# A change to a kernel

A Trainium2 kernel in raw Bass. Each change is traced through the code before it is run; then its result is given, and at the end why.

## The inputs

From the reference program:

~~~python
D_MODEL = 1024
BATCH = 1
SEQ = 256
DEPTH = 1
D_MIX = D_MODEL
GDN_HEADS = 4
GDN_HEAD_DIM = 128
GDN_WIDTH = GDN_HEADS * GDN_HEAD_DIM
CONV_WIDTH = 5
CHUNK = 64
SWA_HEADS = 8
SWA_HEAD_DIM = 64
SWA_WIDTH = SWA_HEADS * SWA_HEAD_DIM
DILATION_PATTERNS = ((128, 1), (512, 4), (2048, 16))
BAND_BLOCK = 64
REL_BUCKETS = 32
REL_MAX_DISTANCE = 1024
D_FF = 2816
EPS = 1e-6
NEG_BIG = -1e30
SPLITS = (3 * GDN_WIDTH, GDN_WIDTH, 2 * GDN_HEADS, 2 * GDN_HEADS, 3 * SWA_WIDTH)
N_IN = sum(SPLITS)
DEPTH_2 = 2
CTX_LEN = 256
GRID_W = 64
HALF = 0.5
N_ADA = 9
CONV_CH = 384
CONV_K = 31
N_HEADS = 8
Q_LORA = 384
KV_LORA = 256
QK_NOPE = 64
QK_ROPE = 32
V_DIM = 64
ROPE_AXIS = QK_ROPE // 2
ROPE_BASE = 10000.0
ATTN_SCALE = (QK_NOPE + QK_ROPE) ** -0.5
Q_BLOCK = 128
FOURIER_GROUPS = 4
FOURIER_GROUP_CH = 128
FOURIER_WIDTH = FOURIER_GROUPS * FOURIER_GROUP_CH
MIX_WIDTH = 2 * CONV_CH + Q_LORA + KV_LORA + QK_ROPE + FOURIER_WIDTH
N_BRANCH = 3
_drawn_inputs = setup_inputs
def setup_inputs(seed=0):
    out = dict(first_inputs(seed))
    for name, value in second_inputs(seed + 1).items():
        if name != "x":
            out[name + "_2"] = value
    return out
def setup_inputs(seed=0):
    import zlib
    import numpy as np
    out = dict(_drawn_inputs(seed))
    spreads = {}
    factors = {'ffn1_norm': 5.448,
     'mix_norm': 4.137,
     'gdn_norm_w': 6.761,
     'q_norm_w': 8.0,
     'k_norm_w': 8.0,
     'rel_bias': 3.091,
     'ffn2_norm': 7.583,
     'final_norm': 2.769,
     'ctx_2': 4.593,
     'g_ffn1_2': 8.0,
     'g_mix_2': 8.0,
     'b_dw_2': 33.544,
     'ln_g_conv_2': 44.355,
     'ln_b_conv_2': 47.88,
     'b_pw_conv_2': 31.231,
     'g_qnorm_2': 8.0,
     'w_uq_2': 2.726,
     'g_kvnorm_2': 8.0,
     'b_fourier_2': 34.124,
     'b_bgate_2': 23.101,
     'g_ffn2_2': 8.0,
     'g_final_2': 7.767}
    for name, (base, spread) in spreads.items():
        noise = np.random.default_rng([zlib.crc32(name.encode()), seed]).standard_normal(out[name].shape)
        drawn = base * np.exp(spread * noise) if base else spread * noise
        out[name] = jnp.asarray(drawn.astype(out[name].dtype))
    for name, factor in factors.items():
        out[name] = (out[name] * factor).astype(out[name].dtype)
    return out
~~~

## The kernel

This version passes the check below. Parts that the changes do not touch are left out, as marked.

~~~python
import math
from contextlib import ExitStack
import numpy as np
import concourse.bass as bass
from concourse import mybir
F32 = mybir.dt.float32
F32R = mybir.dt.float32r
ALU = mybir.AluOpType
ACT = mybir.ActivationFunctionType
AX = mybir.AxisListType.X
D, T, FF = 1024, 256, 2816
NF = FF // 128
# ... lines 13 to 18 stand in the diff
         ("ln_b", 3), ("b_pw", 8), ("g_q", 3), ("g_kv", 2), ("b_f", 8), ("b_bg", 24)]
def columns():
    at, out = 0, {}
    for name, n in COLS1 + [(f"{name}{l}", n) for l in range(2) for name, n in COLS2] + [("g_final", 8), ("cc", 16)]:
        out[name] = (at, n)
# ... lines 24 to 59 stand in the diff
        for m in range(8):
            yield [(f"wbg{l}", k, 128 * m, 128) for k in range(8)]
            yield [(f"wbg{l}", k, 1024 + 128 * m, 128) for k in range(8)]
            yield [(f"wbg{l}", k, 2048 + 128 * m, 128) for k in range(8)]
            yield [(f"wpw{l}", k, 128 * m, 128) for k in range(3)] + [(f"wo{l}", k, 128 * m, 128) for k in range(4)]
# ... lines 65 to 71 stand in the diff
        unit, n = [], 0
        for p in group:
            if n + p[3] > UC:
                units.append((at, n, unit))
                at, unit, n = at + 128 * n, [], 0
            unit.append((p, n))
            n += p[3]
        units.append((at, n, unit))
# ... lines 80 to 95 left out
def const_blocks2():
    out = {}
    rot = np.zeros((128, 128))
    for a in range(2):
        for i in range(8):
            lo, hi = 64 + 16 * a + i, 64 + 16 * a + 8 + i
# ... lines 102 to 125 left out
    def __init__(self, ap):
        self.ap, self.free, self.held = ap, [], False
    def done(self, *toks):
        self.free, self.held = list(toks), False
class Ring:
    def __init__(self, aps):
        self.slots, self.n = [Slot(a) for a in aps], 0
    def get(self):
        while self.slots[self.n % len(self.slots)].held:
            self.n += 1
            assert not all(s.held for s in self.slots)
        s = self.slots[self.n % len(self.slots)]
        self.n += 1
        s.held = True
        return s
def rounds(gens, width):
    gens, active = iter(gens), []
    while True:
        while len(active) < width:
            g = next(gens, None)
            if g is None:
                break
            active.append(g)
        if not active:
            return
        for g in list(active):
            if next(g, active) is active:
                active.remove(g)
        yield
def run(*gens, width=3):
    for _ in rounds(gens, width):
        pass
def beside(main, *others):
    run(main, *others, width=1 + len(others))
class Prog:
    def __init__(self, nc, stack):
        self.nc, self.stack = nc, stack
        self.q = {e: [] for e in ("pe", "act", "dve", "pool", "sp")}
        self.count = dict.fromkeys(self.q, 0)
        self.seen = {}
        self.sems = {}
        self.table = None
        for e in ("pe", "act", "dve", "pool"):
            self.sem(e)
    def sem(self, name):
        if name not in self.sems:
            self.sems[name] = self.stack.enter_context(self.nc.semaphore("s_" + name))
            self.count[name] = 0
        return name
    def wait(self, e, toks):
        for t in toks:
# ... lines 177 to 182 left out
            if self.seen.get((e, name), 0) < value:
                self.seen[e, name] = value
                self.q[e].append(lambda eng, s=self.sems[name], v=value: eng.wait_ge(s, v))
    def do(self, e, fn, *toks, sig=True):
        self.wait(e, toks)
        if sig:
            self.count[e] += 1
            self.q[e].append(lambda eng, s=self.sems[e]: fn(eng).then_inc(s, 1))
        else:
            self.q[e].append(fn)
        return (e, self.count[e])
    def dma(self, out, in_, name, *toks, e="sp"):
        self.wait(e, toks)
        self.sem(name)
# ... lines 197 to 208 stand in the diff
    def ts(self, e, out, a, s1, s2, op0, op1, *toks):
        if s2 is None:
            return self.do(e, lambda g: g.tensor_scalar(out, a, s1, None, op0), *toks)
        return self.do(e, lambda g: g.tensor_scalar(out, a, s1, s2, op0, op1), *toks)
    def stt(self, out, a, s, b, op0, op1, *toks):
        return self.do("dve", lambda g: g.scalar_tensor_tensor(out=out, in0=a, scalar=s, in1=b, op0=op0, op1=op1), *toks)
# ... lines 215 to 222 left out
    def mm(self, out, w, x, start, stop, *toks, sig=None):
        return self.do("pe", lambda g: g.matmul(out, w, x, start=start, stop=stop), *toks,
                       sig=stop if sig is None else sig)
    def tr(self, out, in_, ident, *toks, sig=True):
        return self.do("pe", lambda g: g.transpose(out, in_, ident), *toks, sig=sig)
    def flush(self):
        nc, q = self.nc, self.q
        with nc.Block() as block:
            @block.sync
            def _(eng):
# ... lines 233 to 235 left out
            def _(eng):
# ... lines 237 to 239 left out
            def _(eng):
# ... lines 241 to 243 left out
            def _(eng):
# ... lines 245 to 247 left out
            def _(eng):
                for f in q["pe"]:
                    f(eng)
class Weights:
    def __init__(self, P, dram):
        self.P, self.dram = P, dram
        self.units, _ = plan()
        e = P.stack.enter_context
        self.raw = e(P.nc.sbuf_tensor("w_raw", [128, NR, UC], F32))
        self.hi = e(P.nc.sbuf_tensor("w_hi", [128, NH, UC], F32R))
        self.lo = e(P.nc.sbuf_tensor("w_lo", [128, NH, UC], F32R))
        self.loaded, self.raw_free, self.landed = 0, {}, {}
        self.nsplit, self.split_tok, self.pe_done = 0, {}, {}
# ... lines 261 to 270 stand in the diff
        self.landed[u] = self.P.dma(self.raw[:, u % NR, 0:n], src, f"w{u % NR}", free)
        self.loaded += 1
    def split(self):
        u = self.nsplit
# ... lines 275 to 289 stand in the diff
        assert p == key, (p, key)
        u, m, last = self.u, p[3], self.i == len(ps) - 1
# ... lines 292 to 304 stand in the diff
        program(P, nc, stack, wstream, cols, consts, consts2, bias, xin, out, taps or {}, stop)
        P.flush()
def program(P, nc, stack, wstream, cols, consts, consts2, bias, xin, out, taps, stop):
    ent = stack.enter_context
    def sb(name, shape, dt=F32, st=None):
        return (st or stack).enter_context(nc.sbuf_tensor(name, shape, dt))
    W = Weights(P, wstream)
    X = sb("X", [128, 8, 512])
    UH, UL = sb("UH", [128, 8, 512], F32R), sb("UL", [128, 8, 512], F32R)
    COL, ncol = columns()
    PC = sb("PC", [128, ncol])
    C1 = sb("C1", [128, 256])
    ident, ones = C1[:, 0:128], C1[:, 128:256]
    tmp = sb("TMP", [128, 7, 512])
    TM = Ring([tmp[:, i, :] for i in range(7)])
    ssb = sb("SSB", [128, 3, 512])
    SSR, RBR = Ring([ssb[:, 0, :]]), Ring([ssb[:, i, :] for i in (1, 2)])
    small = sb("SMALL", [128, 8, 8])
    SM = Ring([small[:, i, :] for i in range(8)])
    MOD = sb("MOD", [128, 2, 72, 2])
    MP = GP = Ring([ent(nc.psum_tensor(f"B{i}", [128, 512], F32))[:] for i in range(8)])
    def col(name, k=0, n=1):
        at, _ = COL[name]
        return PC[:, at + k:at + k + n]
    xload = P.dma(X[:], xin.rearrange("p (c t) -> p c t", c=8), "x")
    cload = P.dma(PC[:], cols, "cols")
    c1load = P.dma(C1[:], consts[:, 0:256], "c1")
    tapped = []
    def tap(name, ap, *toks):
        if name in taps:
            tapped.append(P.dma(taps[name], ap, "tap_" + name, *toks))
        if stop == name:
            P.wait("sp", tapped)
            P.flush()
            P.q = {e: [] for e in P.q}
# ... lines 340 to 346 stand in the diff
            wh, wl, ready, last = W.next(key)
            first, end = i == 0, i == len(keys) - 1
            P.mm(ps, wh, xh(i), first, False, ready, *toks, g.free, each and each[i], sig=False)
            P.mm(ps, wh, xl(i), False, False, sig=False)
            t = P.mm(ps, wl, xh(i), False, end, sig=end or last)
            if last:
                W.release(t)
        return g, ps, t
    def cut(hi, lo, src, *toks):
        a = P.act(hi, src, ACT.Copy, *toks)
        b = P.tt("dve", lo, src, hi.bitcast(F32), ALU.subtract, a)
# ... lines 358 to 378 stand in the diff
    def rsqrt(out_, ps, scale, *toks):
        a = P.act(out_, ps, ACT.Ln, *toks, scale=scale, bias=EPS)
        return P.act(out_, out_, ACT.Exp, a, scale=-0.5), a
    def norm_to_u(r, rtok, gcol, n, *toks):
        ready = []
        for k in range(8):
            t = TM.get()
# ... lines 386 to 388 left out
            ready.append(c)
        r.done(a)
        return ready
    def ada_to_u(r, rtok, A, B, n, *toks):
        ready = []
        for k in range(8):
            t = TM.get()
            for s in range(n // 256):
                c = slice(256 * s, 256 * s + 256)
                a = P.stt(t.ap[:, c], X[:, k, c], A(k, s), r.ap[:, c], ALU.mult, ALU.mult, rtok, t.free)
                b = P.act(UH[:, k, c], t.ap[:, c], ACT.Identity, a, *toks, bias=B(k, s))
                d = P.stt(UL[:, k, c], t.ap[:, c], B(k, s), UH[:, k, c].bitcast(F32), ALU.add, ALU.subtract, b)
            t.done(d)
            ready.append(d)
        r.done(a)
        return ready
    uh = lambda n, s=0: (lambda k: UH[:, k, s:s + n])
    ul = lambda n, s=0: (lambda k: UL[:, k, s:s + n])
    def ffn(pre, n, ready, gate, tag):
        with ExitStack() as st:
            HH, HL = sb("HH" + tag, [128, NF, n], F32R, st), sb("HL" + tag, [128, NF, n], F32R, st)
# ... lines 410 to 417 stand in the diff
                gg.done(a)
                b = P.tt("dve", h, h, pu, ALU.mult, a, tu)
                gu.done(b)
# ... lines 421 to 426 stand in the diff
                                lambda k: HL[:, k, :], 128, n, each=cuts)
                xt = add_to_x(m, ps, n, gate, t)
                g.done(xt)
                stat.add(X[:, m, 0:n], xt)
            return stat, xt
    def add_to_x(m, ps, n, gate, tok):
        if gate is None:
            return P.stt(X[:, m, 0:n], ps, 0.5, X[:, m, 0:n], ALU.mult, ALU.add, tok)
        for s in range(n // 256):
# ... lines 436 to 441 stand in the diff
    r, rt = stat.rsqrt(D)
# ... lines 443 to 451 stand in the diff
    for m in range(8):
        g, ps, t = gemm([("wout", k, 128 * m, 128) for k in range(8)], uh(256), ul(256), 128, 256, oready)
        a = P.tt("dve", X[:, m, 0:256], X[:, m, 0:256], ps, ALU.add, t)
# ... lines 455 to 472 stand in the diff
        def tile(name, shape, dt=F32):
            return sb(name, shape, dt, st)
        CN = tile("CN", [128, 18 * 128])
        old = every("pe", "act", "dve")
        cn = P.dma(CN[:], consts[:, 256:2560], "cn", old, e="pool")
# ... lines 478 to 480 left out
        CQ = tile("CQ", [128, 12, 256])
        ZG = tile("ZG", [128, 4, 256])
        KT, VT = tile("KT", [128, 2, 512]), tile("VT", [128, 2, 512])
# ... lines 484 to 506 stand in the diff
                c = P.act(CQ[:, j, :], o, ACT.Silu, b, old)
                acc.done(c)
                done[j] = c
            def gates(h):
                g, ps, t = gemm(win(128 * (12 + h)), uh(256), ul(256), 128, 256)
                yield
                zts.append(P.act(ZG[:, h, :], ps, ACT.Silu, t))
# ... lines 514 to 519 stand in the diff
                for k in range(8):
                    wh, wl, rdy, _ = pc[k]
                    x = slice(128 * i, 128 * i + 128)
                    o = g.ap[:, 16 * i:16 * i + 16]
                    P.mm(o, UH[:, k, x], wh, k == 0, False, rdy, g.free, sig=False)
                    P.mm(o, UH[:, k, x], wl, False, False, sig=False)
                    t = P.mm(o, UL[:, k, x], wh, False, k == 7)
# ... lines 527 to 547 left out
        with ExitStack() as s2:
# ... lines 549 to 620 left out
            def band(c):
                o, pts = None, []
                for h in (2 * c, 2 * c + 1):
# ... lines 624 to 664 left out
                    o = o or MP.get()
                    for kc in range(2):
                        t = P.mm(o.ap[b:b + 64, 0:256], VB[:, kc, 64 * h:64 * h + 64], pt.ap[:, kc, :],
                                 kc == 0, kc == 1, ev, vb, o.free)
                    pt.done(t)
# ... lines 670 to 677 stand in the diff
        h4 = lambda ap: ap.rearrange("p (h c) -> p h c", h=4)
        bc = lambda ap: ap.unsqueeze(1).broadcast_to([128, 4, 128])
        cb = lambda ap: ap.unsqueeze(2).broadcast_to([128, 4, 128])
        hs = lambda ap, h: ap[:, 128 * h:128 * h + 128]
        S = [CQ[:, 8 + 2 * d:10 + 2 * d, :].rearrange("p a b -> p (a b)") for d in range(2)]
# ... lines 683 to 688 left out
        def delta(order, d):
# ... lines 690 to 755 left out
            VB_, KD, VN, WT = Y, UL_, T_, UU
            yield
            vbt = P.tt("dve", h4(VB_), h4(VT[:, i, :]), cb(bcol), ALU.mult, kv, ze)
            if order == 1:
# ... lines 760 to 764 left out
                wt = P.act(WT, m.ap, ACT.Copy, e, ul_, scale=-1.0)
# ... lines 766 to 784 left out
            for h in range(4):
                e = P.mm(hs(m.ap, h), hs(VN, h), hs(IT, h), True, order == 0, vn, it, m.free)
                if order == 1:
                    e = P.mm(hs(m.ap, h), hs(S[d], h), hs(gq, h), False, True, q, sd)
            yield
            if i not in first_o:
                first_o[i] = P.copy("dve", OS[:, :, ck], h4(m.ap), e)
# ... lines 792 to 798 stand in the diff
            s, m, r = TM.get(), MP.get(), TM.get()
            sq = P.act(s.ap, v, ACT.Square, s.free, first_o[0], first_o[1])
            mt = P.mm(m.ap, ones, s.ap, True, True, sq, m.free)
            e, f = rsqrt(r.ap, m.ap, 1.0 / 128, mt, r.free)
            m.done(f)
            yield
            x2 = s.ap.rearrange("p (a b) -> p a b", a=2)
            u = P.stt(x2, v, col("gdn_norm_w"), r.ap.rearrange("p (a b) -> p a b", a=2), ALU.mult, ALU.mult, e, mt)
            r.done(u)
            u = P.tt("dve", x2, x2, ZG[:, 2 * c:2 * c + 2, :], ALU.mult, u, zts)
            _, w = cut(UH[:, 2 * c:2 * c + 2, 0:256], UL[:, 2 * c:2 * c + 2, 0:256], x2, u, uq)
# ... lines 810 to 880 stand in the diff
    sq = every("act")
    for k in range(8):
# ... lines 883 to 889 stand in the diff
    with ExitStack() as st:
        def tile(name, shape, dt=F32, s=None):
            return sb(name + L, shape, dt, s or st)
        old = every("pe", "act", "dve", "pool")
        CVH, CVL = tile("CVH", [128, 3, n], F32R), tile("CVL", [128, 3, n], F32R)
        ATH, ATL = tile("ATH", [128, 4, n], F32R), tile("ATL", [128, 4, n], F32R)
        win = lambda c: [(f"win{l}", k, c, 128) for k in range(8)]
        with ExitStack() as s3:
# ... lines 898 to 900 left out
            VC = tile("VC", [128, 3, ns, 286], F32, s3)
# ... lines 902 to 909 left out
            PTR = Ring([PTT[:, 0], PTT[:, 1]])
            pads = [P.do("pool", lambda g: g.memset(VC[:, :, :, 0:15], 0.0), old),
                    P.do("pool", lambda g: g.memset(VC[:, :, :, 271:286], 0.0))]
# ... lines 913 to 924 stand in the diff
                acc.append(P.ts("dve", AC[:, c], VC[:, c, :, 0:256], col(f"w_dw{l}", 31 * c), col(f"b_dw{l}", c),
                                ALU.mult, ALU.add, b, pads))
            def taps_():
                for i in range(1, 31):
# ... lines 929 to 936 stand in the diff
                yield
                e = P.mm(m.ap[:, 0:n], ones, s.ap[:, 0:n], True, True, a, m.free)
                s.done(e)
                yield
                stat = Stat(n)
                for c in range(3):
                    acc[c] = P.stt(fl(AC[:, c]), m.ap[:, 0:n], -1.0 / 384, fl(AC[:, c]), ALU.mult, ALU.add, e)
# ... lines 944 to 947 left out
                r, rt = stat.rsqrt(384, TM)
# ... lines 949 to 955 left out
            def latent(nt, base, gname, hi, lo, nn, got):
                stat, toks = Stat(nn), []
# ... lines 958 to 977 left out
            def attention():
# ... lines 979 to 982 left out
                g, ps, t = gemm([(f"wkr{l}", k, 0, 96) for k in range(8)], uh(512), ul(512), 96, 512)
                a = P.copy("dve", KR[:], ps, t, old)
                g.done(a)
                m, sm = MP.get(), SM.get()
                for i in range(4):
                    e = P.tr(m.ap[:, 128 * i:128 * i + 128], rk.ap[:, 128 * i:128 * i + 128], ident, rkt, m.free)
                rc = P.copy("dve", sm.ap[:, 0:4], m.ap.rearrange("p (i c) -> p i c", i=4)[:, :, 0:1].rearrange(
# ... lines 990 to 995 stand in the diff
                    g = GP.get()
                    x = slice(128 * i, 128 * i + 128)
                    for k in range(2):
                        wh, wl, rdy, _ = pc[k]
                        P.mm(g.ap, CKH[:, k, x], wh, k == 0, False, rdy, ckt, g.free, sig=False)
                        P.mm(g.ap, CKH[:, k, x], wl, False, False, sig=False)
                        t = P.mm(g.ap, CKL[:, k, x], wh, False, k == 1)
# ... lines 1003 to 1009 left out
                def head(h):
# ... lines 1011 to 1077 left out
        FOH, FOL = tile("FOH", [128, 4, n], F32R), tile("FOL", [128, 4, n], F32R)
# ... lines 1079 to 1115 left out
        YH, YL = tile("YH", [128, 8, n], F32R), tile("YL", [128, 8, n], F32R)
        yt = []
        for m in range(8):
# ... lines 1119 to 1140 left out
            _, u = cut(YH[:, m, :], YL[:, m, :], v[0], a0, adone)
# ... lines 1142 to 1144 left out
        stat = Stat(n)
# ... lines 1146 to 1151 left out
        mix2.stat = stat
        tap("y2" + L, X[:], a)
def host_arrays(inputs):
    a = {k: np.asarray(v, dtype=np.asarray(v).dtype) for k, v in inputs.items()}
    wt = {"f1g": a["ffn1_w_gate"][0], "f1u": a["ffn1_w_up"][0], "f1d": a["ffn1_w_down"][0],
          "f2g": a["ffn2_w_gate"][0], "f2u": a["ffn2_w_up"][0], "f2d": a["ffn2_w_down"][0],
          "win": a["w_in"][0], "wout": a["w_out"][0]}
    for l in range(2):
# ... lines 1160 to 1166 stand in the diff
        kv = a["w_ukv_2"][l].reshape(256, 8, 128)
        wt[f"wkn{l}"] = np.concatenate([kv[:, :, :64], np.zeros((256, 8, 32), np.float32)], axis=2).reshape(256, 768)
        wt[f"wv{l}"] = kv[:, :, 64:].reshape(256, 512)
    units, total = plan()
    stream = np.empty(total, np.float32)
    for at, n, ps in units:
        u = stream[at:at + 128 * n].reshape(128, n)
# ... lines 1174 to 1195 left out
    for name, (at, n) in COL.items():
# ... lines 1197 to 1199 left out
    bias = np.ascontiguousarray(strip[idx].transpose(0, 2, 1))
    xt = a["x"][0].T.reshape(8, 128, 256).transpose(1, 0, 2)
# ... lines 1202 to 1217 left out
~~~

## The check

Each version is built for the chip and then run in the instruction-level simulator with its race detector on. The run must end, and the outputs must be finite and agree with the reference within bounds. A version can fail by a data race, a semaphore race, a deadlock, NaN or inf, wrong values, a read of memory that it has not written, or a refusal by the build. The simulator fills memory that was never written with NaN and refuses most reads of bytes that still belong to an earlier tile.

## Change 1, to the kernel above

~~~diff
--- before.py
+++ after.py
@@ -13,6 +13,8 @@
 EPS = 1e-6
 UC = 1024
 NR, NH, AHEAD = 4, 3, 2
+FILL = {"mix1": 5, "swa": 28, "gdn": 13, "f2": 6, "f10": 6, "conv0": 8, "lat0": 2, "head0": 4, "f20": 0, "f11": 6,
+        "conv1": 6, "lat1": 2, "head1": 1, "f21": 6}
 COLS1 = [("ffn1_norm", 8), ("mix_norm", 8), ("ffn2_norm", 8), ("final_norm", 8), ("conv_w", 60),
          ("gdn_norm_w", 1), ("q_norm_w", 1), ("k_norm_w", 1), ("dt_bias", 8), ("a_log", 8)]
 COLS2 = [("b_ada", 72), ("g_ffn1", 8), ("g_mix", 8), ("g_ffn2", 8), ("w_dw", 93), ("b_dw", 3), ("ln_g", 3),
@@ -24,36 +26,48 @@
         at += n
     return out, at
 def pieces():
+    adas = iter([(l, m, k) for l in range(2) for m in range(18) for k in range(0, 8, 2)])
+    def fill(n, name):
+        for l, m, k in [next(adas) for _ in range(n)]:
+            yield [(f"{name}{l}", k, 512 * m, 512), (f"{name}{l}", k + 1, 512 * m, 512)]
     def ffn(p):
-        for j in range(NF):
+        yield [(p + x, k, 0, 128) for k in range(8) for x in "gu"]
+        for j in range(1, NF):
             yield [(p + "g", k, 128 * j, 128) for k in range(8)]
             yield [(p + "u", k, 128 * j, 128) for k in range(8)]
         for m in range(8):
             yield [(p + "d", k, 128 * m, 128) for k in range(NF)]
     yield from ffn("f1")
-    for j in range(12):
+    yield from fill(FILL["mix1"], "adr")
+    yield [("win", k, 128 * j, 128) for k in range(8) for j in range(2)]
+    for j in range(2, 12):
         yield [("win", k, 128 * j, 128) for k in range(8)]
     for j in range(12, 16):
         yield [("win", k, 128 * j, 128) for k in range(8)]
     yield [("win", k, 2048, 16) for k in range(8)]
     for j in range(12):
         yield [("win", k, 2064 + 128 * j, 128) for k in range(8)]
-    for l in range(2):
-        for m in range(18):
-            yield [(f"ada{l}", k, 512 * m, 512) for k in range(8)]
+    yield from fill(FILL["swa"], "ada")
+    yield from fill(FILL["gdn"], "adr")
     for m in range(8):
         yield [("wout", k, 128 * m, 128) for k in range(8)]
+    yield from fill(FILL["f2"], "adr")
     yield from ffn("f2")
     for l in range(2):
+        yield from fill(FILL[f"f1{l}"], "adr")
         yield from ffn(f"f1{l}")
-        for c in range(3):
+        yield from fill(FILL[f"conv{l}"], "adr")
+        yield [(f"win{l}", k, c, 128) for k in range(8) for c in (384, 0)]
+        for c in range(1, 3):
             yield [(f"win{l}", k, 384 + 128 * c, 128) for k in range(8)]
             yield [(f"win{l}", k, 128 * c, 128) for k in range(8)]
         for j in range(5):
+            yield from fill(FILL[f"lat{l}"], "adr")
             yield [(f"win{l}", k, 768 + 128 * j, 128) for k in range(8)]
         yield [(f"wkr{l}", k, 0, 96) for k in range(8)]
         yield [(f"wv{l}", k, 0, 512) for k in range(2)]
         for h in range(8):
+            yield from fill(FILL[f"head{l}"], "adr")
             yield [(f"wuq{l}", k, 96 * h, 96) for k in range(3)] + [(f"wkn{l}", k, 96 * h, 96) for k in range(2)]
         for j in range(4):
             yield [(f"win{l}", k, 1440 + 128 * j, 128) for k in range(8)]
@@ -65,7 +79,9 @@
             yield [(f"wf{l}", k, 128 * m, 128) for k in range(4)]
         for m in range(8):
             yield [(f"wout{l}", k, 128 * m, 128) for k in range(8)]
+        yield from fill(FILL[f"f2{l}"], "adr")
         yield from ffn(f"f2{l}")
+    assert next(adas, None) is None
 def plan():
     units, at = [], 0
     for group in pieces():
@@ -197,12 +213,15 @@
         self.count[name] += 16
         self.q[e].append(lambda eng, s=self.sems[name]: eng.dma_start(out, in_).then_inc(s, 16))
         return (name, self.count[name])
+    def exp_table(self):
+        if self.table != "exp":
+            self.q["act"].append(lambda eng: eng.preload_act_table_set("natural_log_exp_and_others"))
+        self.table = "exp"
     def act(self, out, in_, f, *toks, **kw):
-        if f in (ACT.Exp, ACT.Ln, ACT.Silu, ACT.Sigmoid):
-            table = "natural_log_exp_and_others" if f in (ACT.Exp, ACT.Ln) else f
-            if table != self.table and table != f:
-                self.q["act"].append(lambda eng: eng.preload_act_table_set(table))
-            self.table = table
+        if f in (ACT.Exp, ACT.Ln):
+            self.exp_table()
+        elif f in (ACT.Silu, ACT.Sigmoid):
+            self.table = f
         return self.do("act", lambda g: g.activation(out, in_, f, **kw), *toks)
     def tt(self, e, out, a, b, op, *toks):
         return self.do(e, lambda g: g.tensor_tensor(out, a, b, op), *toks)
@@ -261,10 +280,13 @@
         self.u, self.i = 0, 0
         for _ in range(NR):
             self.load()
+    def kind(self, u):
+        return self.units[u][2][0][0][0][:3] if u < len(self.units) else None
+    def pump(self):
+        while self.loaded < len(self.units) and self.loaded - NR in self.raw_free:
+            self.load()
     def load(self):
         u = self.loaded
-        if u >= len(self.units):
-            return
         at, n, _ = self.units[u]
         src = bass.AP(tensor=self.dram.tensor, offset=at, ap=[[n, 128], [1, n]])
         free = self.raw_free[u - NR] if u >= NR else None
@@ -275,15 +297,18 @@
         if u >= len(self.units):
             return
         s, n = u % NH, self.units[u][1]
+        if self.kind(u) == "adr":
+            self.nsplit += 1
+            return
         raw, hi, lo = self.raw[:, u % NR, 0:n], self.hi[:, s, 0:n], self.lo[:, s, 0:n]
         reader = self.pe_done[u - NH] if u >= NH else None
         a = self.P.act(hi, raw, ACT.Copy, self.landed[u], reader)
-        pool = self.units[u][2][0][0][0].startswith("ada") and u % 5 < 2
+        pool = self.kind(u) == "ada" and u % 5 < 2
         b = self.P.tt("pool" if pool else "dve", lo, raw, hi.bitcast(F32), ALU.subtract, a)
         self.split_tok[u] = b
         self.raw_free[u] = b
         self.nsplit += 1
-        self.load()
+        self.pump()
     def next(self, key):
         at, n, ps = self.units[self.u]
         p, c = ps[self.i]
@@ -292,13 +317,19 @@
         if self.i == 0:
             while self.nsplit < min(u + AHEAD + 1, len(self.units)):
                 self.split()
-        out = (self.hi[:, u % NH, c:c + m], self.lo[:, u % NH, c:c + m], self.split_tok[u], last)
+        if self.kind(u) == "adr":
+            out = (self.raw[:, u % NR, c:c + m], None, self.landed[u], last)
+        else:
+            out = (self.hi[:, u % NH, c:c + m], self.lo[:, u % NH, c:c + m], self.split_tok[u], last)
         self.i += 1
         if last:
             self.u, self.i, self.last = u + 1, 0, u
         return out
     def release(self, tok):
         self.pe_done[self.last] = tok
+        if self.kind(self.last) == "adr":
+            self.raw_free[self.last] = tok
+            self.pump()
 def build(nc, wstream, cols, consts, consts2, bias, xin, out, taps=None, stop=None):
     with ExitStack() as stack:
         P = Prog(nc, stack)
@@ -340,7 +371,20 @@
             P.flush = lambda: None
     def every(*engines):
         return [(e, P.count[e]) for e in engines]
+    def pair(keys, n, ready):
+        ada.fill()
+        gs = [GP.get(), GP.get()]
+        for i, key in enumerate(keys):
+            g, k = gs[i % 2], i // 2
+            wh, wl, rdy, last = W.next(key)
+            P.mm(g.ap[:, 0:n], wh, UH[:, k, 0:n], k == 0, False, rdy, g.free, ready[k], sig=False)
+            P.mm(g.ap[:, 0:n], wh, UL[:, k, 0:n], False, False, sig=False)
+            t = P.mm(g.ap[:, 0:n], wl, UH[:, k, 0:n], False, k == 7, sig=True)
+            if last:
+                W.release(t)
+        return [(g, g.ap[:, 0:n], t) for g in gs]
     def gemm(keys, xh, xl, m, n, *toks, each=None):
+        ada.fill()
         g = GP.get()
         ps = g.ap[0:m, 0:n]
         for i, key in enumerate(keys):
@@ -358,21 +402,30 @@
         return a, b
     class Stat:
         def __init__(self, n):
-            self.s, self.n, self.tok = SSR.get(), n, None
+            self.s, self.n, self.tok, self.late = SSR.get(), n, None, None
         def add(self, ap, *toks):
             if self.tok is None:
                 self.tok = P.act(self.s.ap[:, 0:self.n], ap, ACT.Square, self.s.free, *toks)
                 return self.tok
+            self.settle()
             t = TM.get()
             a = P.act(t.ap[:, 0:self.n], ap, ACT.Square, t.free, *toks)
-            self.tok = P.tt("dve", self.s.ap[:, 0:self.n], self.s.ap[:, 0:self.n], t.ap[:, 0:self.n], ALU.add,
-                            a, self.tok)
-            t.done(self.tok)
+            self.late = (t, a)
             return a
-        def rsqrt(self, count, ring=RBR):
+        def settle(self):
+            if self.late:
+                t, a = self.late
+                self.tok = P.tt("dve", self.s.ap[:, 0:self.n], self.s.ap[:, 0:self.n], t.ap[:, 0:self.n], ALU.add,
+                                a, self.tok)
+                t.done(self.tok)
+        def rsqrt(self, count, ring=RBR, before=0):
             m, r, n = MP.get(), ring.get(), self.n
-            a = P.mm(m.ap[:, 0:n], ones, self.s.ap[:, 0:n], True, True, self.tok, m.free, c1load)
+            t, a = self.late
+            P.mm(m.ap[:, 0:n], ones, self.s.ap[:, 0:n], True, False, self.tok, m.free, c1load)
+            ada.fill(before)
+            a = P.mm(m.ap[:, 0:n], ones, t.ap[:, 0:n], False, True, a)
             self.s.done(a)
+            t.done(a)
             b, m_free = rsqrt(r.ap[:, 0:n], m.ap[:, 0:n], 1.0 / count, a, r.free)
             m.done(m_free)
             return r, b
@@ -410,8 +463,11 @@
             cuts = []
             old = every("pe", "act", "dve", "pool")
             for j in range(NF):
-                gg, pg, tg = gemm([(pre + "g", k, 128 * j, 128) for k in range(8)], uh(n), ul(n), 128, n, each=ready)
-                gu, pu, tu = gemm([(pre + "u", k, 128 * j, 128) for k in range(8)], uh(n), ul(n), 128, n)
+                if j == 0:
+                    (gg, pg, tg), (gu, pu, tu) = pair([(pre + x, k, 0, 128) for k in range(8) for x in "gu"], n, ready)
+                else:
+                    gg, pg, tg = gemm([(pre + "g", k, 128 * j, 128) for k in range(8)], uh(n), ul(n), 128, n)
+                    gu, pu, tu = gemm([(pre + "u", k, 128 * j, 128) for k in range(8)], uh(n), ul(n), 128, n)
                 t = TM.get()
                 h = t.ap[:, 0:n]
                 a = P.act(h, pg, ACT.Silu, tg, t.free)
@@ -421,6 +477,7 @@
                 c, d = cut(HH[:, j, :], HL[:, j, :], h, b, old)
                 t.done(d)
                 cuts.append(d)
+            P.exp_table()
             stat = Stat(n)
             for m in range(8):
                 g, ps, t = gemm([(pre + "d", k, 128 * m, 128) for k in range(NF)], lambda k: HH[:, k, :],
@@ -436,6 +493,7 @@
             c = slice(256 * s, 256 * s + 256)
             a = P.stt(X[:, m, c], ps[:, c], gate(m, s), X[:, m, c], ALU.mult, ALU.add, tok)
         return a
+    ada = Modulation(P, W, MP, MOD, col, TM, sb, ident, cload, c1load, cut)
     stat = Stat(256)
     for k in range(8):
         stat.add(X[:, k, 0:256], xload)
@@ -443,9 +501,9 @@
     ready = norm_to_u(r, rt, lambda k: col("ffn1_norm", k), 256)
     stat, xt = ffn("f1", 256, ready, None, "a")
     tap("x1", X[:, :, 0:256], xt)
-    r, rt = stat.rsqrt(D)
+    r, rt = stat.rsqrt(D, before=FILL["mix1"] // 2)
     ready = norm_to_u(r, rt, lambda k: col("mix_norm", k), 256, every("pe"))
-    mix1(P, nc, stack, sb, W, gemm, cut, rsqrt, tap, every, col, TM, MP, GP, SM, RBR, SSR, X, UH, UL, uh, ul,
+    mix1(P, nc, stack, sb, W, gemm, pair, ada, cut, rsqrt, tap, every, col, TM, MP, GP, SM, RBR, SSR, X, UH, UL, uh, ul,
          ready, consts, bias, ident, ones, cload, c1load, MOD)
     stat = Stat(256)
     oready = every("act", "dve")
@@ -455,18 +513,18 @@
         g.done(a)
         stat.add(X[:, m, 0:256], a)
     tap("x2", X[:, :, 0:256], a)
-    r, rt = stat.rsqrt(D)
+    r, rt = stat.rsqrt(D, before=FILL["f2"] // 2)
     ready = norm_to_u(r, rt, lambda k: col("ffn2_norm", k), 256, every("pe"))
     stat, xt = ffn("f2", 256, ready, None, "b")
-    r, rt = stat.rsqrt(D)
+    r, rt = stat.rsqrt(D, before=FILL["f10"] // 2)
     old = every("act")
     for k in range(8):
         a = P.stt(X[:, k, 0:256], X[:, k, 0:256], col("final_norm", k), r.ap[:, 0:256], ALU.mult, ALU.mult, rt, old, xt)
     r.done(a)
     tap("x3", X[:, :, 0:256], a)
-    block2(P, nc, stack, sb, W, gemm, cut, rsqrt, tap, every, col, TM, MP, GP, SM, RBR, SSR, X, UH, UL, uh, ul,
+    block2(P, nc, stack, sb, W, gemm, pair, ada, cut, rsqrt, tap, every, col, TM, MP, GP, SM, RBR, SSR, X, UH, UL, uh, ul,
            consts2, ident, ones, MOD, Stat, ffn, ada_to_u, add_to_x, a, out)
-def mix1(P, nc, stack, sb, W, gemm, cut, rsqrt, tap, every, col, TM, MP, GP, SM, RBR, SSR, X, UH, UL, uh, ul,
+def mix1(P, nc, stack, sb, W, gemm, pair, ada, cut, rsqrt, tap, every, col, TM, MP, GP, SM, RBR, SSR, X, UH, UL, uh, ul,
          ready, consts, bias, ident, ones, cload, c1load, MOD):
     names = list(const_blocks())
     with ExitStack() as st:
@@ -484,23 +542,21 @@
         OS = tile("OS", [128, 4, 256])
         G, BETA = tile("G", [128, 2, 8]), tile("BETA", [128, 2, 8])
         GA = tile("GA", [128, 6, 16])
-        CS, CSR = tile("CSIL", [128, 8, 2]), tile("CSR", [128, 8, 4], F32R)
         win = lambda c, m=128: [("win", k, c, m) for k in range(8)]
-        csi = P.act(CS[:], col("cc", 0, 16).rearrange("p (k v) -> p k v", k=8), ACT.Silu, old, cload)
-        _, csr = cut(CSR[:, :, 0:2], CSR[:, :, 2:4], CS[:], csi)
         with ExitStack() as s2:
             CV = sb("CV", [128, 12, 260], F32, s2)
             pads = [P.do("pool", lambda g: g.memset(CV[:, :, 0:2], 0.0), old),
                     P.do("pool", lambda g: g.memset(CV[:, :, 258:260], 0.0))]
             done, zts = [None] * 12, []
+            first = pair([("win", k, 128 * j, 128) for k in range(8) for j in range(2)], 256, ready)
             def conv(j):
-                g, ps, t = gemm(win(128 * j), uh(256), ul(256), 128, 256, each=ready)
+                g, ps, t = first[j] if j < 2 else gemm(win(128 * j), uh(256), ul(256), 128, 256)
                 a = P.act(CV[:, j, 2:258], ps, ACT.Copy, t, old)
                 g.done(a)
                 yield
                 acc = TM.get()
                 o = acc.ap[:, 0:256]
-                b = P.ts("dve", o, CV[:, j, 0:256], col("conv_w", 5 * j), None, ALU.mult, None, a, acc.free, pads)
+                b = P.act(o, CV[:, j, 0:256], ACT.Copy, a, acc.free, pads, scale=col("conv_w", 5 * j))
                 for i in range(1, 5):
                     b = P.stt(o, CV[:, j, i:i + 256], col("conv_w", 5 * j + i), o, ALU.mult, ALU.add, b)
                 yield
@@ -514,6 +570,7 @@
                 g.done(zts[-1])
             run(*[conv(j) for j in range(12)], *[gates(h) for h in range(4)])
             tap("conv", CQ[:], done)
+            ada.fill()
             pc = [W.next(k) for k in win(2048, 16)]
             g = GP.get()
             for i in range(2):
@@ -670,8 +727,7 @@
                 yield
                 _, u = cut(UH[:, 4 + c, 0:256], UL[:, 4 + c, 0:256], o.ap[:, 0:256], t, uq)
                 o.done(u)
-            ada = modulation(P, W, MP, MOD, col, TM, CSR, csr, ident, cload)
-            beside(rounds([band(c) for c in range(4)], 3), limited(ada, 40))
+            beside(rounds([band(c) for c in range(4)], 3), ada.steps(FILL["swa"]))
             tap("uswa", UH[:, 4:8, 0:256].bitcast(F32), every("act"))
             swa_done = every("act", "dve", "pe", "pool")
         GT_ = tile("GDN", [128, 4, 7, 512])
@@ -792,7 +848,7 @@
             else:
                 first_o[i] = P.tt("dve", OS[:, :, ck], OS[:, :, ck], h4(m.ap), ALU.add, e, first_o[i])
             m.done(first_o[i])
-        beside(rounds([delta(o, d) for o in range(2) for d in range(2)], 4), ada)
+        beside(rounds([delta(o, d) for o in range(2) for d in range(2)], 4), ada.steps(FILL["gdn"] - 5))
         tap("os", OS[:], first_o[0], first_o[1])
         def finish(c):
             v = OS[:, 2 * c:2 * c + 2, :]
@@ -810,71 +866,89 @@
             s.done(w)
         run(finish(0), finish(1))
         tap("ugdn", UH[:, 0:4, 0:256].bitcast(F32), every("act"))
-def limited(gen, n):
-    for _ in range(n):
-        if next(gen, gen) is gen:
+class Modulation:
+    def __init__(self, P, W, MP, MOD, col, TM, sb, ident, cload, c1load, cut):
+        self.P, self.W, self.MP, self.MOD, self.col, self.TM, self.ident = P, W, MP, MOD, col, TM, ident
+        self.cs, self.cr, self.bank, self.late, self.count = sb("CSIL", [128, 8, 4]), sb("CSR", [128, 8, 4], F32R), None, None, 0
+        self.loads = [cload, c1load]
+        zero = P.do("pool", lambda g: g.memset(self.cs[:, :, 2:4], 0.0))
+        a = P.act(self.cs[:, :, 0:2], col("cc", 0, 16).rearrange("p (k v) -> p k v", k=8), ACT.Silu, cload)
+        self.ready = [*cut(self.cr[:, :, 0:2], self.cr[:, :, 2:4], self.cs[:, :, 0:2], a), a, zero]
+    def fill(self, most=1000):
+        P, W = self.P, self.W
+        self.finish()
+        while most and W.kind(W.u) in ("ada", "adr"):
+            most -= 1
+            at = W.units[W.u][2][0][0]
+            l, m, k = int(at[0][3]), at[2] // 512, at[1]
+            self.finish()
+            self.bank = self.bank or self.MP.get()
+            o = self.bank.ap[0:4, :]
+            for i in (k, k + 1):
+                wh, wl, rdy, last = W.next((at[0], i, 512 * m, 512))
+                if wl is None:
+                    t = P.mm(o, self.cs[:, i, :], wh, i == 0, i == 7, rdy, self.ready, self.bank.free, sig=last)
+                else:
+                    P.mm(o, self.cr[:, i, :], wh, i == 0, False, rdy, self.ready, self.bank.free, sig=False)
+                    t = P.mm(o, self.cr[:, i, :], wl, False, i == 7, sig=last)
+            W.release(t)
+            self.count += 1
+            if k == 6:
+                s = self.TM.get()
+                a = P.act(s.ap[0:4, :], o, ACT.Copy, t, s.free)
+                self.bank.done(a)
+                self.bank, self.late = None, (l, m, s, a)
+    def finish(self):
+        if not self.late:
             return
-        yield
-def modulation(P, W, MP, MOD, col, TM, CSR, csr, ident, cload):
-    for l in range(2):
-        for m in range(18):
-            b = MP.get()
-            for k in range(8):
-                wh, wl, rdy, last = W.next((f"ada{l}", k, 512 * m, 512))
-                P.mm(b.ap[0:4, :], CSR[:, k, :], wh, k == 0, False, rdy, csr, b.free, sig=False)
-                t = P.mm(b.ap[0:4, :], CSR[:, k, :], wl, False, k == 7, sig=last)
-                if last:
-                    W.release(t)
-                    if k < 7:
-                        yield
-            s = TM.get()
-            a = P.act(s.ap[0:4, :], b.ap[0:4, :], ACT.Copy, t, s.free)
-            b.done(a)
+        P, (l, m, s, a) = self.P, self.late
+        self.late = None
+        b = self.MP.get()
+        for j in range(4):
+            t = P.tr(b.ap[:, 4 * j:4 * j + 4], s.ap[0:4, 128 * j:128 * j + 128], self.ident[0:4, 0:4], a, b.free,
+                     self.loads)
+        s.done(t)
+        bias = self.col(f"b_ada{l}", 4 * m, 4).unsqueeze(2).broadcast_to([128, 4, 2])
+        q = b.ap[:, 0:16].rearrange("p (j v) -> p j v", j=4)
+        o = self.MOD[:, l, 4 * m:4 * m + 4, :]
+        u = P.tt("dve", o, q[:, :, 0:2], bias, ALU.add, t, self.loads)
+        self.done = P.tt("dve", o, o, q[:, :, 2:4], ALU.add, u)
+        b.done(self.done)
+    def steps(self, n):
+        for _ in range(n):
+            self.fill(1)
             yield
-            b = MP.get()
-            for j in range(4):
-                t = P.tr(b.ap[:, 4 * j:4 * j + 4], s.ap[0:4, 128 * j:128 * j + 128], ident[0:4, 0:4], a, b.free)
-            s.done(t)
-            yield
-            bias = col(f"b_ada{l}", 4 * m, 4).unsqueeze(2).broadcast_to([128, 4, 2])
-            q = b.ap[:, 0:16].rearrange("p (j v) -> p j v", j=4)
-            o = MOD[:, l, 4 * m:4 * m + 4, :]
-            u = P.tt("dve", o, q[:, :, 0:2], bias, ALU.add, t, cload)
-            u = P.tt("dve", o, o, q[:, :, 2:4], ALU.add, u)
-            b.done(u)
-def block2(P, nc, stack, sb, W, gemm, cut, rsqrt, tap, every, col, TM, MP, GP, SM, RBR, SSR, X, UH, UL, uh, ul,
+def block2(P, nc, stack, sb, W, gemm, pair, ada, cut, rsqrt, tap, every, col, TM, MP, GP, SM, RBR, SSR, X, UH, UL, uh, ul,
            consts2, ident, ones, MOD, Stat, ffn, ada_to_u, add_to_x, xt, out):
     old = every("pe", "act", "dve", "pool")
     DER = sb("DER", [128, 2, 6, 8, 2])
-    der = []
-    for l in range(2):
-        for i, g in enumerate(("g_ffn1", "g_mix", "g_ffn2")):
-            sc = MOD[:, l, 24 * i + 8:24 * i + 16, :]
-            gv = col(f"{g}{l}", 0, 8).unsqueeze(2).broadcast_to([128, 8, 2])
-            a = P.ts("dve", DER[:, l, i], sc, 1.0, None, ALU.add, None, old)
-            der.append(P.tt("dve", DER[:, l, i], DER[:, l, i], gv, ALU.mult, a))
-            f = 1.0 if i == 1 else 0.5
-            der.append(P.ts("dve", DER[:, l, 3 + i], MOD[:, l, 24 * i + 16:24 * i + 24, :], f, None, ALU.mult, None))
+    def derive(l, i, name):
+        ada.finish()
+        assert ada.count >= 72 * l + 24 * (i + 1)
+        gv = col(f"{name}{l}", 0, 8).unsqueeze(2).broadcast_to([128, 8, 2])
+        a = P.ts("dve", DER[:, l, i], MOD[:, l, 24 * i + 8:24 * i + 16, :], 1.0, None, ALU.add, None, ada.done)
+        b = P.tt("dve", DER[:, l, i], DER[:, l, i], gv, ALU.mult, a)
+        f = 1.0 if i == 1 else 0.5
+        return [b, P.ts("dve", DER[:, l, 3 + i], MOD[:, l, 24 * i + 16:24 * i + 24, :], f, None, ALU.mult, None)]
     A = lambda l, i: (lambda k, s: DER[:, l, i, k, s:s + 1])
     B = lambda l, i: (lambda k, s: MOD[:, l, 24 * i + k, s:s + 1])
     gate = lambda l, i: (lambda k, s: DER[:, l, 3 + i, k, s:s + 1])
-    tap("mod", MOD[:], der)
     stat = Stat(512)
     for k in range(8):
-        stat.add(X[:, k, :], xt, der)
+        stat.add(X[:, k, :], xt)
     for l in range(2):
         n = 512 if l == 0 else 256
-        r, rt = stat.rsqrt(D)
-        ready = ada_to_u(r, rt, A(l, 0), B(l, 0), 512, every("pe"), der)
+        r, rt = stat.rsqrt(D, before=FILL[f"f1{l}"])
+        ready = ada_to_u(r, rt, A(l, 0), B(l, 0), 512, every("pe"), derive(l, 0, "g_ffn1"))
         stat, xt = ffn(f"f1{l}", 512, ready, gate(l, 0), f"c{l}")
         tap(f"y1{l}", X[:], xt)
-        r, rt = stat.rsqrt(D)
-        ready = ada_to_u(r, rt, A(l, 1), B(l, 1), 512, every("pe"))
-        mix2(P, nc, stack, sb, W, gemm, cut, rsqrt, tap, every, col, TM, MP, GP, SM, RBR, X, UH, UL, uh, ul,
+        r, rt = stat.rsqrt(D, before=FILL[f"conv{l}"] // (2 - l))
+        ready = ada_to_u(r, rt, A(l, 1), B(l, 1), 512, every("pe"), derive(l, 1, "g_mix"))
+        mix2(P, nc, stack, sb, W, gemm, pair, ada, cut, rsqrt, tap, every, col, TM, MP, GP, SM, RBR, X, UH, UL, uh, ul,
              consts2, ident, ones, ready, l, n, Stat, add_to_x, gate)
         stat = mix2.stat
-        r, rt = stat.rsqrt(D)
-        ready = ada_to_u(r, rt, A(l, 2), B(l, 2), n, every("pe"))
+        r, rt = stat.rsqrt(D, before=FILL[f"f2{l}"])
+        ready = ada_to_u(r, rt, A(l, 2), B(l, 2), n, every("pe"), derive(l, 2, "g_ffn2"))
         stat, xt = ffn(f"f2{l}", n, ready, gate(l, 2), f"d{l}")
         tap(f"y3{l}", X[:], xt)
     r, rt = stat.rsqrt(D)
@@ -883,7 +957,7 @@
         a = P.stt(X[:, k, 0:256], X[:, k, 0:256], col("g_final", k), r.ap[:, 0:256], ALU.mult, ALU.mult, rt, sq, xt)
         o = P.dma(out[:, 256 * k:256 * k + 256], X[:, k, 0:256], "out", a)
     P.wait("sp", [o])
-def mix2(P, nc, stack, sb, W, gemm, cut, rsqrt, tap, every, col, TM, MP, GP, SM, RBR, X, UH, UL, uh, ul,
+def mix2(P, nc, stack, sb, W, gemm, pair, ada, cut, rsqrt, tap, every, col, TM, MP, GP, SM, RBR, X, UH, UL, uh, ul,
          consts2, ident, ones, ready, l, n, Stat, add_to_x, gate):
     ns = n // 256
     L = str(l)
@@ -913,12 +987,13 @@
             sv = lambda ap: ap.rearrange("p (s t) -> p s t", s=ns)
             fl = lambda ap: ap.rearrange("p s t -> p (s t)")
             acc = []
+            first = pair([(f"win{l}", k, c, 128) for k in range(8) for c in (384, 0)], n, ready)
             for c in range(3):
-                g, ps, t = gemm(win(384 + 128 * c), uh(n), ul(n), 128, n, each=ready)
+                g, ps, t = gemm(win(384 + 128 * c), uh(n), ul(n), 128, n) if c else first[0]
                 s = TM.get()
                 a = P.act(s.ap[:, 0:n], ps, ACT.Sigmoid, t, s.free)
                 g.done(a)
-                g, ps, t = gemm(win(128 * c), uh(n), ul(n), 128, n)
+                g, ps, t = gemm(win(128 * c), uh(n), ul(n), 128, n) if c else first[1]
                 b = P.tt("dve", VC[:, c, :, 15:271], sv(s.ap[:, 0:n]), sv(ps), ALU.mult, a, t, old)
                 g.done(b)
                 s.done(b)
@@ -929,8 +1004,7 @@
                     for c in range(3):
                         acc[c] = P.stt(AC[:, c], VC[:, c, :, i:i + 256], col(f"w_dw{l}", 31 * c + i), AC[:, c],
                                        ALU.mult, ALU.add, acc[c])
-                    if i % 2 == 0:
-                        yield
+                    yield
                 s, m = TM.get(), MP.get()
                 a = P.tt("dve", s.ap[:, 0:n], fl(AC[:, 0]), fl(AC[:, 1]), ALU.add, acc, s.free)
                 a = P.tt("dve", s.ap[:, 0:n], s.ap[:, 0:n], fl(AC[:, 2]), ALU.add, a)
@@ -990,6 +1064,7 @@
                     "p i c -> p (i c)"), e, sm.free)
                 m.done(rc)
                 yield
+                ada.fill()
                 pc = [W.next((f"wv{l}", k, 0, 512)) for k in range(2)]
                 vt = []
                 for i in range(4):
@@ -1160,7 +1235,8 @@
         for f in (1, 2):
             wt[f"f{f}{l}g"], wt[f"f{f}{l}u"], wt[f"f{f}{l}d"] = (
                 a[f"w1_ffn{f}_2"][l], a[f"w3_ffn{f}_2"][l], a[f"w2_ffn{f}_2"][l])
-        wt[f"ada{l}"], wt[f"win{l}"], wt[f"wpw{l}"] = a["w_ada_2"][l], a["w_in_2"][l], a["w_pw_conv_2"][l]
+        wt[f"ada{l}"] = wt[f"adr{l}"] = a["w_ada_2"][l]
+        wt[f"win{l}"], wt[f"wpw{l}"] = a["w_in_2"][l], a["w_pw_conv_2"][l]
         wt[f"wuq{l}"], wt[f"wo{l}"], wt[f"wf{l}"] = a["w_uq_2"][l], a["w_o_mla_2"][l], a["w_fourier_2"][l]
         wt[f"wbg{l}"], wt[f"wout{l}"] = a["w_bgate_2"][l], a["w_out_2"][l]
         wt[f"wkr{l}"] = np.concatenate([np.zeros((1024, 64), np.float32), a["w_in_2"][l][:, 1408:1440]], axis=1)
~~~

### Trace

1. Inventory, in diff order.
   - `FILL`: per-phase counts of modulation weight units.
   - `pieces()`: `fill` groups of two 512-wide pieces, interleaved g/u, win and conv groups for `pair`, and a closing assert.
   - `exp_table`/`act`: the preload is split out of `act`.
   - `Weights`: `kind`, `pump`, `adr` units read from `w_raw` unsplit, `release` freeing raw slots.
   - `pair`: two banks fed together. `gemm` now calls `ada.fill()`.
   - `Stat`: the last square stays in a TM slot (`late`) and is summed on PE in `rsqrt`, with `before` fill units.
   - `ffn`: `pair` for j=0, plus `P.exp_table()`.
   - `mix1`: CSIL/CSR removed, `pair`, first conv tap on ACT, `ada.steps`.
   - `Modulation` class: CSIL [128,8,4], CSR, one PSUM bank and one TM slot held across calls.
   - `block2`: `derive` per sublayer replaces the up-front DER loop.
   - `mix2`: `pair`, a yield on every tap, `ada.fill()` before wv.
   - `host_arrays`: `adr` aliases `ada` weights.

2. Does the unit count close? The iterator gives 2·18·4 = 144. The fills give 5+28+13+6+6+8+5·2+8·4+0+6+6+5·2+8·1+6 = 144, so `assert next(adas, None) is None` holds. Each unit is 512+512 = 1024 = UC, so `last` is true on its second piece.

3. Can `assert ada.count >= 72 * l + 24 * (i + 1)` fire?
   - derive(0,0): 5+28+13+6+6 = 58, against 24.
   - derive(0,1): 58 plus 8//2 = 62, against 48.
   - derive(0,2): 108, against 72.
   - derive(1,0): 108+6 = 114, against 96.
   - derive(1,1): 114+6//1 = 120, against 120.
   - derive(1,2): 138+6 = 144, against 144.
   - Equality is enough. `ada.finish()` runs first and flushes the pending group. The assert closes.

4. Raw slots, NR=4, NH=3. Starting unit u splits up to u+2, which needs `landed[u+2]` and so `raw_free[u-2]`. If u-2 is `adr`, its `release` set that and called `pump`. Load u+2 waits for that token. For an `adr` unit the matmul waits `self.landed[u]`. The slot is reloaded only after the PE token of its last read, so one DMA is in flight per `w{slot}` semaphore.

5. Hi/lo slots: split(u) waits `self.pe_done[u - NH]`. If u-3 is `adr`, the slot's last real reader is an earlier unit. The PE token of u-3 comes later, and the Trainium skill's TensorE page states that MATMULs complete in program order. Closed.

6. One accumulation group may mix kinds: m=1 has k=0 as `adr` and k=2,4,6 as `ada`. Rows 0:2 receive cs·W and then hi·W; rows 2:4 receive zero (memset, token in `self.ready`) and then lo·W. `start` is only at i==0 and the whole group stays in one held bank. `finish` adds `q[:, :, 0:2]` and `q[:, :, 2:4]`. Values are right. The fp32 operands are both in SBUF and the output is [4,512], which is one bank.

7. `pair`: i=0..15, g = i%2, k = i//2. Each bank starts at k==0 and stops at k==7. Units end at i=7 and i=15, with signalled t. The weight order `for k in range(8) for x in "gu"` matches. `ready[k]` is waited by PE before UH[:, k].

8. `Stat`: with eight adds, the first gives `tok`; adds 2..7 are settled by adds 3..8, and add 8 remains in `late`. PE sums `self.s` (waits `tok`) and `t` (waits `a`) in bank m, `start` only on the first. The fill between them uses another bank, because m is held. The slots are released with the second PE token. Closed.

9. First tap: `P.act(o, ..., ACT.Copy, ..., scale=col("conv_w", 5 * j))`. The bytes of PC were awaited on ACT by the Silu in `Modulation.__init__`. The ScalarE page allows a [128,1] pointer scale, and `stt` waits `b`. The builder's handling of Copy with a pointer scale is not printed, so nothing is concluded.

10. Deadlock: every wait names a token already emitted in one global emission order, and the signalled last matmuls give `release` real counts. No cycle appears.

11. DER, the moved producer. Old code emitted all `der` before `stat.add(X[:, k, :], xt, der)`. ACT therefore waited for the DER writes, and `rt` followed from those squares, so the VectorE reader that waited `rtok` was ordered behind DER. New code has `stat.add(X[:, k, :], xt)` and `r, rt = stat.rsqrt(...)`, and only then evaluates `derive(l, 0, "g_ffn1")` as an argument.

12. By hand for l=0, i=0. Let VectorE's count be c after `finish`.
   - `ts` writes DER[:,0,0], c+1, waits `ada.done`.
   - `tt` rewrites DER[:,0,0], c+2, waits c+1.
   - `ts` writes DER[:,0,3], c+3, no wait.
   - Then `ada_to_u`, k=0, s=0: `a = P.stt(t.ap[:, c], X[:, k, c], A(k, s), r.ap[:, c], ..., rtok, t.free)`, where `A` is DER[:,0,0,0,0:1].

13. Is there a wait for c+2? The derive tokens go in `*toks`, and those appear only in `b = P.act(UH..., a, *toks, ...)`. `rtok` is an ACT token emitted before derive. `t.free` is from a TM slot released earlier; the newest candidate, `s.done(t)` in `finish`, is a PE token from before c+1. So VectorE reads DER with its own write at c+2 unawaited.

14. Does queue order cover it? The VectorE page says DRAIN does not make a same-engine read-after-write safe, and names exactly the [P,1] scalar operand case. It also says one intervening op removes the stale read, and c+3 intervenes, so values may well be right. No semaphore orders the pair, though, and a race detector looks for that order. The kernel elsewhere names same-engine tokens for such pairs, as in `P.stt(o, ..., b)`.

15. Extent: `d` waits ACT's `b`, which waited `*toks`. From k=0, s=1 on, the reads are ordered. Only the first `stt` after each of the six `derive` calls is exposed, and that holds on every schedule. The later gate reads are ordered the same way.

16. Remaining: every tap now yields, so the conv `Stat` comes later beside latent and attention. SSR has one slot and the schedule's lines are left out, so no finding follows.

17. Weighing: counts, slots, banks and accumulation close. The fault that stands is the unawaited VectorE read of DER in `ada_to_u`, first met at the l=0 ffn of `block2`. If the detector accepts VectorE program order, the version should pass. The forecast is a data race report, with modest doubt on that point.

Verdict before the run: it fails with a data race (chance of passing: 35 in 100).

### Result

The version failed with a data race.

~~~text
RaceCondition: Single-core race (core 0)
READ(DER) without proper synchronization with prior op WRITE(DER) which is DVE instruction #699, but this READ is only synchronized with DVE instructions through #698.
Prior Instruction I-6412 : DVE TensorTensor wait:S[s_dve]>=666 out=[dt.float32@DER_set:[[192, 128], [1, 16]]] in=[dt.float32@DER_set:[[192, 128], [1, 16]], dt.float32@PC_set+183:[[621, 128], [1, 8], [0, 2]]] op=AluOpType.mult  update:S[s_dve]++1
Current Instruction I-6415 : DVE TensorScalarPtr wait:S[s_act]>=554 out=[dt.float32@TMP_set+1024:[[3584, 128], [1, 256]]] in=[dt.float32@X_set:[[4096, 128], [1, 256]], dt.float32@DER_set:[[192, 128], [1, 1]], dt.float32@SSB_set+512:[[1536, 128], [1, 256]]] op0=AluOpType.mult reverse0=False op1=AluOpType.mult reverse1=False apply_transpose=False is_tensor_scalar_addr=False is_scalar_tensor_tensor=True is_tensor_tensor_scan=False negate_second_output=False  update:S[s_dve]++1
~~~

## Trying a fix

Step 13 found it. I-6412 is `derive`'s `tt`, DVE instruction #699, waiting `s_dve`>=666. I-6415 is the first `stt` of `ada_to_u`; it waits only `s_act`>=554 and is ordered through #698. That `stt` must also wait for the tokens in `*toks`.

~~~diff
--- before.py
+++ after.py
@@ -449,5 +449,5 @@
             for s in range(n // 256):
                 c = slice(256 * s, 256 * s + 256)
-                a = P.stt(t.ap[:, c], X[:, k, c], A(k, s), r.ap[:, c], ALU.mult, ALU.mult, rtok, t.free)
+                a = P.stt(t.ap[:, c], X[:, k, c], A(k, s), r.ap[:, c], ALU.mult, ALU.mult, rtok, t.free, *toks)
                 b = P.act(UH[:, k, c], t.ap[:, c], ACT.Identity, a, *toks, bias=B(k, s))
                 d = P.stt(UL[:, k, c], t.ap[:, c], B(k, s), UH[:, k, c].bitcast(F32), ALU.add, ALU.subtract, b)
~~~

The first `stt` now waits for both tokens of `derive`, so its read of DER follows the rewrite, and the one line serves all six calls. The added PE wait names work already emitted, so no cycle appears. No slot, bank or byte count changes. MOD as bias is already covered by `*toks` on ACT. The remaining doubt is a later fault that this race hid, perhaps around the mixed units or in left-out lines of `mix2`. Chance of passing: 77 in 100.

The patched version passed the check.

The pass confirms the cause and cures the fault in the simulator; the patched version was not run on a chip. The PE token in `*toks` adds no order, since `rtok` already follows that matmul. The token of `derive`'s last `ts` is more than this read needs, as `A(k, s)` reads only `DER[:, l, i]`. The change stays whole, and the printed code shows no other place to mend.

## Why change 1 failed

VectorE queue order does not order a same-engine read after a write; the message and the VectorE page both say so. Before the change, `stat.add(X[:, k, :], xt, der)` made ACT wait for the DER writes, so `rtok` carried their order.

Harm on a chip is unclear. The page measured stale `[P,1]` operands back to back and says one intervening DVE op removes them. In the code the second `ts` of `derive` lies between.

The trace in hindsight. The forecast of the trace was right. Steps 11 to 13 decided it, and step 15's account of which reads are exposed agrees with the code.

Step 13 has one false remark: "the newest candidate, `s.done(t)` in `finish`". `Stat.rsqrt` runs its fill and only then calls `t.done(a)`, so that release is newer in the call traced by hand, where the `ada.finish()` of `derive` has nothing pending at count 58. It is also a PE token from before the `DER` writes, so the finding stands.

Recounted and right: 144 units, and counts 58, 62, 108, 114, 120, 144.

The patched version's pass settles, for the simulator, the Copy with a pointer scale left open in step 9, and the conv `Stat` order in step 16, which rested on left-out lines. Step 14's "values may well be right" was not tested by either run.

To carry over. When a producer moves from before a statistic to after it, list each reader that was ordered only through that statistic's token. Check that each such reader, a `[P,1]` scalar operand and a reader on the producer's own engine included, is still ordered after the new producer: by its own wait, by an earlier wait on its engine, through a chain of waits over another engine, or, on the producer's own engine, by an explicit drain between the two.
